# A change to a kernel

A Trainium2 kernel in Tile for eight cores. Each change is traced through the code before it is run; then its result is given, and at the end why.

## The inputs

From the reference program:

~~~python
D_MODEL = 1024
BATCH = 1
SEQ = 1024
DEPTH = 1
CHUNK = 64
NORM_EPS = 1e-6
MIX_WIDTH = D_MODEL
POOL_WIDTH = MIX_WIDTH // 2
POOL_WINDOWS = (2, 4, 8, 16)
POOL_GROUPS = len(POOL_WINDOWS)
POOL_GROUP_DIM = POOL_WIDTH // POOL_GROUPS
GDN_HEAD_DIM = 128
GDN_WIDTH = MIX_WIDTH - POOL_WIDTH
GDN_HEADS = GDN_WIDTH // GDN_HEAD_DIM
CONV_WIDTH = 4
SPLIT_POINTS = (POOL_WIDTH, POOL_WIDTH + GDN_WIDTH, POOL_WIDTH + 2 * GDN_WIDTH, POOL_WIDTH + 3 * GDN_WIDTH, POOL_WIDTH + 4 * GDN_WIDTH, POOL_WIDTH + 4 * GDN_WIDTH + GDN_HEADS)
IN_PROJ_COLS = POOL_WIDTH + 4 * GDN_WIDTH + 2 * GDN_HEADS
PEER_HEADS = 8
PEER_N_KEYS = 128
PEER_N_EXPERTS = PEER_N_KEYS * PEER_N_KEYS
PEER_QUERY_DIM = 256
PEER_HALF = PEER_QUERY_DIM // 2
PEER_TOPK = 16
PEER_TOKEN_BLOCK = 128
kernel_name = "hybrid_pool_gdn_peer_block"
~~~

The reference program's inputs, by name, type and shape, before any split over the cores:

~~~text
x: bfloat16 [1, 1024, 1024]
norm_mix_gain: bfloat16 [1, 1024]
w_in: bfloat16 [1, 1024, 2568]
conv_w: bfloat16 [1, 4, 1536]
a_log: bfloat16 [1, 4]
dt_bias: bfloat16 [1, 4]
gdn_out_gain: bfloat16 [1, 128]
w_pool: bfloat16 [1, 4, 128, 128]
b_pool: bfloat16 [1, 4, 128]
pool_scale: bfloat16 [1, 512]
w_out: bfloat16 [1, 1024, 1024]
norm_ffn_gain: bfloat16 [1, 1024]
peer_w_query: bfloat16 [1, 1024, 2048]
peer_sub_keys_1: bfloat16 [1, 8, 128, 128]
peer_sub_keys_2: bfloat16 [1, 8, 128, 128]
peer_expert_u: bfloat16 [1, 16384, 1024]
peer_expert_v: bfloat16 [1, 16384, 1024]
norm_final_gain: bfloat16 [1024]
~~~

## The kernel

This version passes the check below. Parts that the changes do not touch are left out, as marked.

~~~python
import numpy as np
import concourse.bass as bass
from concourse import mybir
F32 = mybir.dt.float32
F32R = mybir.dt.float32r
BF = mybir.dt.bfloat16
I32 = mybir.dt.int32
A = mybir.AluOpType
AF = mybir.ActivationFunctionType
AX = mybir.AxisListType
GRP = [list(range(8))]
P = 128
EPS = 1e-6
BIG = 1.0e9
WINS = (2, 4, 8, 16)
NC_CAND = 50
def input_shard_spec():
    sh = ("core_a", "core_b", "hbm")
    return {"peer_expert_u": (None, sh, None), "peer_expert_v": (None, sh, None)}
def _tailconsts():
    p = np.arange(P)
    pad = np.zeros((P, 136), np.float32)
    pad[p, 8 + 8 * (p % 16)] = 1.0
    blk = (p[:, None] // 8 == p[None, :] // 8).astype(np.float32)
    sel = (p[:, None] == p[None, :] % 8).astype(np.float32)
    return np.concatenate([pad, blk, sel], axis=1)
def _percore():
    out = np.zeros((8, 65), np.float32)
    for r in range(8):
        pos = r * P + np.arange(16)
        for g, w in enumerate(WINS):
            out[r, g * 16:(g + 1) * 16] = 1.0 / np.minimum(pos + 1, w)
        out[r, 64] = 0.0 if r == 0 else 1.0
    return out
def kernel(tc, ins, outs):
    nc = tc.nc
    V, S, PE, G, SY = nc.vector, nc.scalar, nc.tensor, nc.gpsimd, nc.sync
# ... lines 38 to 45 left out
    def psA(name="pa"):
        return ps.tile([P, 512], F32, name=name, tag="A", bufs=2)
    def psB(name="pb"):
        return ps.tile([P, 1024], BF, name=name, tag="BU", bufs=2)
    def psU(name="pu"):
        return ps.tile([P, 1024], BF, name=name, tag="BU", bufs=2)
    def psC(name="pc"):
        return ps.tile([P, 512], F32, name=name, tag="C", bufs=2)
    def psF(name="pf"):
        return ps.tile([P, 512], F32, name=name, tag="F", bufs=2)
    xr = pp.tile([P, 1024], BF, name="xr")
    front = tc.sbuf_pool(name="front", bufs=1)
    fp = front.__enter__()
    xh = fp.tile([16, 1024], BF, name="xh", tag="wideb", bufs=1)
    prm = fp.tile([56, P], BF, name="prm")
    prm2 = fp.tile([8, P], BF, name="prm2")
    pct = fp.tile([P, 4, 16], F32, name="pct")
    mask = fp.tile([16, 1], F32, name="mask")
    gvec = fp.tile([P, 8], BF, name="gvec")
    ogain = fp.tile([P, P], BF, name="ogain")
    w_ba = fp.tile([P, 8, 8], BF, name="w_ba")
    S.preload_act_table_set("natural_log_exp_and_others")
    SY.dma_start(out=xr[:], in_=x2[bass.ds(pid * P, P), :])
    SY.dma_start(out=xh[:], in_=x2[bass.ds(((pid + 7) % 8) * P + 112, 16), :])
    S.dma_start(out=prm[48:56, :], in_=ins["norm_mix_gain"][0].rearrange("(k c) -> k c", c=P))
    S.dma_start(out=mask[:], in_=pc_d[bass.ds(pid, 1), 64:65].rearrange("o f -> (o f)").partition_broadcast(16))
    S.dma_start(out=prm[0:48, :], in_=ins["conv_w"][0].rearrange("j (t c) -> (j t) c", c=P))
    iof = fp.tile([P, P], F32, name="iof", tag="rdgt", bufs=2)
# ... lines 74 to 80 left out
    def wslot(name):
        return pp.tile([P, 8, 512], BF, name=name, tag="wslot", bufs=6)
    def uaslot(name):
        return pp.tile([P, 4, 1024], BF, name=name, tag="ua", bufs=5)
    def agbuf(name):
        return pp.tile([P, 8, 1024], BF, name=name, tag="ag", bufs=1)
    wk, wv, wq, wp_, wz = (wslot(n) for n in ("w_k", "w_v", "w_q", "w_p", "w_z"))
    un = []
    def load_un(n, gate=None):
        for e in range(len(un), len(un) + n):
            t = fp.tile([P, 1024], BF, name="un", tag="un", bufs=NUN)
            if gate is not None:
                G.tensor_copy(t[0:1, 0:1], gate)
            SY.dma_start(out=t[:], in_=ins["peer_expert_u"][0, e * P:(e + 1) * P, :])
            un.append(t)
    def load_w(t, c0, parts=1):
        if parts == 2:
            for i in range(2):
                if i == 1:
                    SY.dma_start(out=w_ba[:], in_=w_in[:, 2560:2568].rearrange("(k p) c -> p k c", p=P))
                SY.dma_start(out=t[:, :, i * 256:(i + 1) * 256], in_=w_in[:, c0 + i * 256:c0 + (i + 1) * 256].rearrange("(k p) c -> p k c", p=P))
            return
        SY.dma_start(out=t[:], in_=w_in[:, c0:c0 + 512].rearrange("(k p) c -> p k c", p=P))
    wout = []
    def load_wout(i, gate=None):
        t = wslot("wout")
        tv_ = t[:].rearrange("p a b -> p (a b)").rearrange("p (k c) -> p k c", k=4)
        if gate is not None:
            G.tensor_copy(tv_[0:1, 0, 0:1], gate)
        SY.dma_start(out=tv_, in_=ins["w_out"][0, i * 512:(i + 1) * 512, :].rearrange("(k p) c -> p k c", p=P))
        wout.append(tv_)
    wqry = []
    def load_wqry(i, gate=None):
        t = wslot("wqry")
        if gate is not None:
            G.tensor_copy(t[0:1, 0, 0:1], gate)
        SY.dma_start(out=t[:], in_=ins["peer_w_query"][0, :, i * 512:(i + 1) * 512].rearrange("(k p) c -> p k c", p=P))
        wqry.append(t)
    NUN = 8
    load_w(wk, 1024, 2)
# ... lines 121 to 124 left out
    wpool = fp.tile([P, 4, P], BF, name="wpool")
    SY.dma_start(out=wpool[:], in_=ins["w_pool"][0].rearrange("g c d -> c g d"))
    load_wout(0)
    load_un(4)
    gffn = pp.tile([P, 1024], BF, name="gffn")
    SY.dma_start(out=gffn[:], in_=ins["norm_ffn_gain"][0].partition_broadcast(P))
    NT = 144
    ENG = mybir.EngineType
    man = tc.manual_schedule(engines={ENG.PE, ENG.DVE, ENG.Activation})
    man.__enter__()
    ident = pp.tile([P, P], BF, name="ident")
    V.tensor_scalar(out=ident[:], in0=iof[:], scalar1=0.0, scalar2=None, op0=A.is_equal)
    ident_f = fp.tile([P, P], F32, name="ident_f")
    V.tensor_scalar(out=ident_f[:], in0=iof[:], scalar1=0.0, scalar2=None, op0=A.is_equal)
    tri_f = fp.tile([P, P], F32, name="tri_f")
    V.tensor_scalar(out=tri_f[:], in0=iof[:], scalar1=0.0, scalar2=None, op0=A.is_ge)
    maskL = fp.tile([P, P], BF, name="maskL", tag="msk", bufs=1)
    V.tensor_scalar(out=maskL[:], in0=iof[:], scalar1=0.0, scalar2=BIG, op0=A.is_ge, op1=A.mult)
    maskU = fp.tile([P, P], BF, name="maskU")
    V.tensor_scalar(out=maskU[:], in0=iof[:], scalar1=0.0, scalar2=-BIG, op0=A.is_lt, op1=A.mult)
    ones = fp.tile([P, P], F32, name="ones")
    V.memset(ones[:], 1.0)
    nhalf = pp.tile([P, 8], F32, name="nhalf")
    V.memset(nhalf[:], -0.5)
    epsc = pp.tile([P, 1], F32, name="epsc")
    V.memset(epsc[:], EPS)
    onec = pp.tile([P, 1], F32, name="onec")
    V.memset(onec[:], 1.0)
    def rsq(dst, src, n, eps, eng=G):
        eng.tensor_scalar(out=dst, in0=src, scalar1=eps, scalar2=None, op0=A.add)
        G.tensor_tensor(out=dst, in0=dst, in1=nhalf[:, 0:n], op=A.pow)
    def rsq_act(dst, src):
        S.activation(out=dst, in_=src, func=AF.Ln, bias=epsc[0:dst.shape[0], :])
        S.activation(out=dst, in_=dst, func=AF.Exp, scale=-0.5)
    def spin(n):
        sp = psF("spin")
        for _ in range(n):
            PE.matmul(sp[:].rearrange("p (a b) -> p a b", a=4), lhsT=ident[:], rhs=ident[:].unsqueeze(1).to_broadcast([P, 4, P]), start=True, stop=True)
    spin(5)
    sqj = fp.tile([P, 1024], BF, name="sqj", tag="fv", bufs=1)
    rcol = fp.tile([P, 1], F32, name="rcol")
    rhal = fp.tile([16, 1], F32, name="rhal")
    V.tensor_scalar(out=xh[:], in0=xh[:], scalar1=mask[:], scalar2=None, op0=A.mult)
    S.activation(out=sqj[:], in_=xr[:], func=AF.Square, scale=1.0 / 32, accum_out=rcol[:])
    rsq_act(rcol[:], rcol[:])
    S.activation(out=sqj[0:16, :], in_=xh[:], func=AF.Square, scale=1.0 / 32, accum_out=rhal[:])
    rsq_act(rhal[:], rhal[:])
    prmT_ps = ps.tile([P, 1024], BF, name="prmtp", tag="F", bufs=2)
    PE.transpose(prmT_ps[:, 0:56], prm[:], ident[0:56, 0:56])
    prmT = fp.tile([P, 56], F32, name="prmT")
    V.tensor_copy(prmT[:], prmT_ps[:, 0:56])
    def convw(j, t):
        return prmT[:, j * 12 + t:j * 12 + t + 1]
    diag = fp.tile([P, 12, 4, P], BF, name="diag")
    def mkdiag(t0, eng, n=4):
        for t in range(t0, t0 + n):
            for j in range(4):
                if eng is S:
                    S.activation(out=diag[:, t, j, :], in_=ident[:], func=AF.Copy, scale=convw(j, t))
                else:
                    eng.tensor_scalar(out=diag[:, t, j, :], in0=ident[:], scalar1=convw(j, t), scalar2=None, op0=A.mult)
    mkdiag(7, G, 1)
    mkdiag(6, G, 1)
    xT = fp.tile([P, 8, NT], BF, name="xT")
# ... lines 189 to 199 left out
    rdg = fp.tile([P, NT], F32, name="rdg", tag="rdgt", bufs=2)
    V.tensor_scalar(out=rdg[:, 0:P], in0=ident_f[:], scalar1=rcol[:], scalar2=None, op0=A.mult)
    V.tensor_scalar(out=rdg[0:16, P:NT], in0=ident_f[0:16, 0:16], scalar1=rhal[:], scalar2=None, op0=A.mult)
    rbc = fp.tile([P, NT], F32, name="rbc")
    raw = fp.tile([P, 12, 132], BF, name="raw")
    def proj_tile(w, c, acc, i):
        for k in range(8):
            PE.matmul(acc[:, i * 132:(i + 1) * 132], lhsT=w[:, k, c * P:(c + 1) * P], rhs=xT[:, k, 12:NT], start=(k == 0), stop=(k == 7))
    def proj_evac(t0, b2, acc):
        V.tensor_tensor(out=raw[:, t0 + b2 * 2:t0 + b2 * 2 + 2, :], in0=acc[:, 0:264].rearrange("p (a t) -> p a t", a=2),
                        in1=rbc[:, 12:NT].unsqueeze(1).to_broadcast([P, 2, 132]), op=A.mult)
    def conv_mm(cps, t0, cs):
        for c in cs:
            for j in range(4):
                PE.matmul(cps[:, c * P:(c + 1) * P], lhsT=raw[:, t0 + c, 1 + j:1 + j + P], rhs=diag[:, t0 + c, j, :], start=(j == 0), stop=(j == 3))
    silu = {}
    def silu_tanh(nm, cps):
        th_ = fp.tile([P, 4, P], F32, name="th_" + nm, tag="fth", bufs=1)
        s_ = fp.tile([P, 4, P], BF, name="s_" + nm)
        cv = cps[:].rearrange("p (h d) -> p h d", h=4)
        S.activation(out=th_[:], in_=cv, func=AF.Tanh, scale=0.5)
        silu[nm] = s_
        return lambda: V.scalar_tensor_tensor(out=s_[:], in0=th_[:], scalar=1.0, in1=cv, op0=A.add, op1=A.mult)
    def silu_evac(nm, cps):
        silu_tanh(nm, cps)()
    def bc(t, n=4):
        return t.unsqueeze(2).to_broadcast([P, n, P])
    def mm4(out_ps, lhs, rhs, start=True, stop=True):
        for h in range(4):
            PE.matmul(out_ps[:, h * P:(h + 1) * P], lhsT=lhs[:, h, :], rhs=rhs[:, h, :], start=start, stop=stop)
    def v4(t):
        return t[:].rearrange("p (h d) -> p h d", h=4)
    def sscale(dst, src, cols):
        for h in range(4):
            S.activation(out=dst[:, h, :], in_=src[:, h, :], func=AF.Copy, scale=cols[:, h:h + 1])
    def mask_mm(acc, m):
        PE.matmul(acc[:].rearrange("p (a b) -> p a b", a=4), lhsT=ident[:], rhs=m[:].unsqueeze(1).to_broadcast([P, 4, P]), start=True, stop=False, skip_group_check=True)
    def gcum_mm(acc):
        for h in range(4):
            PE.matmul(acc[:, h * P:(h + 1) * P], lhsT=gbc[:, h, :], rhs=tri_f[:], start=False, stop=True, skip_group_check=True)
    sml = {}
    def small(name, n=4):
        sml[name] = fp.tile([P, n], F32, name=name)
        return sml[name]
# ... lines 244 to 249 left out
    gbc = fp.tile([P, 4, P], F32, name="gbc")
    mkdiag(4, S, 2)
    S.activation(out=ea[:], in_=gvec[:, 0:4], func=AF.Exp)
# ... lines 253 to 269 left out
    S.activation(out=ab8[:], in_=ab8[:], func=AF.Exp, scale=-1.0)
    S.activation(out=ab8[:], in_=ab8[:], func=AF.Ln, bias=onec[:])
# ... lines 272 to 274 left out
    GB = psC("GB")
# ... lines 276 to 291 left out
    DB = fp.tile([P, 4, P], F32, name="DB", tag="fdb", bufs=1)
    DTI = fp.tile([P, 4, P], F32, name="DTI")
    for h in range(4):
        S.activation(out=DB[:, h, :], in_=GB[:, h * P:(h + 1) * P], func=AF.Exp, bias=gcb[:, h:h + 1], scale=-1.0)
# ... lines 296 to 298 left out
    kT = fp.tile([P, 4, P], BF, name="kT")
# ... lines 300 to 303 left out
    sq = fp.tile([P, 4, P], BF, name="sq_", tag="sqb", bufs=1)
# ... lines 305 to 318 left out
        S.activation(out=dst[:], in_=src, func=AF.Exp)
    def nb(name):
        return fp.tile([P, 2, 2, P], BF, name=name, tag=name, bufs=2)
    Ps = [nb("Pm0"), nb("Pm1")]
    XTs = [fp.tile([P, 2, P], BF, name="XT%d" % g, tag="XT%d" % g, bufs=2) for g in range(2)]
# ... lines 324 to 333 left out
    XT = fp.tile([P, 4, P], BF, name="XT")
    uT = [uaslot("uT") for _ in range(4)]
    unext = [0]
    def u_tile(mode, psf=None):
        i = unext[0]
        unext[0] += 1
        dst = uT[i // 4][:, i % 4, :]
        tpu = (psf or psU)()
        for k in range(8):
            PE.transpose(tpu[:, k * P:(k + 1) * P], un[i][:, k * P:(k + 1) * P], ident[:])
        def ev():
            if mode == "S":
                S.copy(dst, tpu[:])
            elif mode == "V":
                V.tensor_copy(dst, tpu[:])
            else:
                V.tensor_copy(dst[:, 0:576], tpu[:, 0:576])
                S.copy(dst[:, 576:1024], tpu[:, 576:1024])
        return ev
    cdI = fp.tile([P, 4, P], BF, name="cdI")
    rw = fp.tile([P, 4, P], BF, name="rw")
    kd = fp.tile([P, 4, P], BF, name="kd")
    vb = fp.tile([P, 4, P], BF, name="vb", tag="bvb", bufs=1)
    ident2 = fp.tile([P, P], BF, name="ident2", tag="msk", bufs=1)
# ... lines 358 to 364 left out
    pT = fp.tile([P, 4, NT], F32, name="pT")
    fl = {}
    def pool_tile(g):
        if g % 2 == 0:
            fl["pp"] = psF("pps")
        acc, i = fl["pp"], g % 2
        for k in range(8):
            PE.matmul(acc[:, i * NT:(i + 1) * NT], lhsT=wp_[:, k, g * P:(g + 1) * P], rhs=xT[:, k, :], start=(k == 0), stop=(k == 7))
    def pool_evac(b2):
        V.tensor_tensor(out=pT[:, b2 * 2:b2 * 2 + 2, :], in0=fl["pp"][:, 0:2 * NT].rearrange("p (a t) -> p a t", a=2),
                        in1=rbc[:].unsqueeze(1).to_broadcast([P, 2, NT]), op=A.mult)
# ... lines 376 to 390 left out
    def apply_mm(g, nP):
        xp = psC("xp")
        old = XTs[g]
        for h in range(2):
            if g == 1:
                PE.matmul(xp[:, h * P:(h + 1) * P], lhsT=ident[:], rhs=old[:, h, :], start=True, stop=False)
            PE.matmul(xp[:, h * P:(h + 1) * P], lhsT=nP[:, 0, h, :], rhs=old[:, h, :], start=(g == 0), stop=True)
        return xp
    def apply_ev(g, xp, last):
        xv = xp[:, 0:256].rearrange("p (h d) -> p h d", h=2)
        old = XTs[g]
        if last:
            dst = XT[:, g * 2:g * 2 + 2, :]
        else:
            XTs[g] = fp.tile([P, 2, P], BF, name="XTn", tag="XT%d" % g, bufs=2)
            dst = XTs[g][:]
        if g == 0:
            V.tensor_tensor(out=dst, in0=xv, in1=old[:], op=A.add)
        else:
            S.copy(dst, xv)
# ... lines 411 to 435 left out
    for lev in range(6):
        last = lev == 5
        cur, nxt, xps = list(Ps), [None, None], []
        for g in range(2):
            if not last:
                nxt[g] = square(g, lev == 4)
            xps.append(apply_mm(g, cur[g]))
        for g in range(2):
            apply_ev(g, xps[g], last)
# ... lines 445 to 447 left out
    wn = fp.tile([P, 4, P], BF, name="wn")
    uu = fp.tile([P, 4, P], BF, name="uu")
    MN = fp.tile([P, 2, 4, P], BF, name="MN")
    def pair(lhs, rhs, dst, tile_fn):
        for g in range(2):
            acc = tile_fn("pair")
            for h in range(2):
                PE.matmul(acc[:, h * P:(h + 1) * P], lhsT=lhs[:, g * 2 + h, :], rhs=rhs[:, g * 2 + h, :], start=True, stop=True)
            (V.tensor_copy if g == 0 else S.copy)(dst[:, g * 2:g * 2 + 2], acc[:, 0:256].rearrange("p (h d) -> p h d", h=2))
# ... lines 457 to 461 left out
        PE.matmul(mps[:, h * P:(h + 1) * P], lhsT=wn[:, h, :], rhs=kd[:, h, :], start=False, stop=True, skip_group_check=True)
    V.tensor_copy(MN[:, 0], v4(mps))
    nps = psC("nps")
    mm4(nps, kd, uu)
    S.copy(MN[:, 1], v4(nps))
    ag1 = agbuf("ag1")
    with tc.collective(replica_groups=GRP, shared_outs=[ag1[:]], sems=1) as cc:
        cc.remote_dma_broadcast_einops(ag1[:], MN[:].rearrange("p a h d -> p (a h d)"), remote_sem=cc.sems[0], repeat="R p f -> S p R f")
        cc.wait_inc(cc.sems[0], 16, acquire=[ag1[:]])
    Sall = uaslot("Sall")[:].rearrange("p a (b h d) -> p (a b) h d", b=2, h=4)
    V.memset(Sall[:, 0], 0.0)
    qa0 = psF("qp")
    proj_tile(wq, 0, qa0, 0)
    proj_tile(wq, 1, qa0, 1)
    proj_evac(0, 0, qa0)
    qa1 = psA("qp")
    proj_tile(wq, 2, qa1, 0)
    proj_tile(wq, 3, qa1, 1)
    proj_evac(0, 1, qa1)
    pool_tile(0)
    pool_tile(1)
    pool_evac(0)
    cq = psF("convq")
    conv_mm(cq, 0, range(4))
    silu_evac("q", cq)
    q4 = silu["q"]
    pool_tile(2)
    pool_tile(3)
    pool_evac(1)
    GB2 = psC("GB2")
    mask_mm(GB2, maskU)
    gcum_mm(GB2)
    p2ps = psU()
    PE.transpose(p2ps[:, 0:8], prm2[:], ident[0:8, 0:8])
    prm2T = fp.tile([P, 8], F32, name="prm2T")
    V.tensor_copy(prm2T[:], p2ps[:, 0:8])
    V.tensor_tensor(out=prm2T[:, 0:4], in0=prm2T[:, 0:4], in1=prm2T[:, 4:8], op=A.mult)
    w1 = fp.tile([P, 4, NT], F32, name="w1")
    w2 = fp.tile([P, 4, NT], F32, name="w2")
    G.tensor_tensor(out=w1[:, :, 1:NT], in0=pT[:, :, 1:NT], in1=pT[:, :, 0:NT - 1], op=A.add)
    G.tensor_tensor(out=w2[:, 1:4, 3:NT], in0=w1[:, 1:4, 3:NT], in1=w1[:, 1:4, 1:NT - 2], op=A.add)
    G.tensor_tensor(out=w1[:, 2:4, 7:NT], in0=w2[:, 2:4, 7:NT], in1=w2[:, 2:4, 3:NT - 4], op=A.add)
    G.tensor_tensor(out=w2[:, 3:4, 15:NT], in0=w1[:, 3:4, 15:NT], in1=w1[:, 3:4, 7:NT - 8], op=A.add)
    qd = fp.tile([P, 4, P], BF, name="qd")
    qT = fp.tile([P, 4, P], BF, name="qT")
    zps = psF("zps")
    def z_mm(k0):
        for k in range(k0, k0 + 4):
            PE.matmul(zps[:], lhsT=xT[:, k, 16:NT], rhs=wz[:, k, :], start=(k == 0), stop=(k == 7))
    tp = psB()
    for h in range(4):
        PE.transpose(tp[:, h * P:(h + 1) * P], q4[:, h, :], ident[:])
    S.copy(qT[:], tp[:, 0:512].rearrange("p (h d) -> p h d", h=4))
    for h in range(4):
        S.activation(out=DTI[:, h, :], in_=GB2[:, h * P:(h + 1) * P], func=AF.Exp, bias=ngc[:, h:h + 1])
    sscale(qd, q4, egc)
    z_mm(0)
    qk = psA("qk")
    mm4(qk, kT, qT)
    z_mm(4)
    qkT = fp.tile([P, 4, P], BF, name="qkT")
    V.tensor_tensor(out=qkT[:], in0=v4(qk), in1=DTI[:], op=A.mult)
    RT = fp.tile([P, 4, P], BF, name="RT")
    dT = fp.tile([P, 4, P], BF, name="dT")
    tmpd = fp.tile([P, 4, 16], F32, name="tmpd")
    def pool_diff(gs):
        for g in gs:
            src = (w1, w2, w1, w2)[g]
            V.tensor_tensor(out=tmpd[:, g, :], in0=src[:, g, 16:32], in1=pct[:, g, :], op=A.mult)
            V.scalar_tensor_tensor(out=dT[:, g, 16:P], in0=src[:, g, 32:NT], scalar=1.0 / WINS[g], in1=pT[:, g, 32:NT], op0=A.mult, op1=A.subtract)
    gz = fp.tile([P, 4, P], F32, name="gz", tag="fdb", bufs=1)
    zr = fp.tile([P, 4, P], F32, name="zr", tag="fv", bufs=1)
    sq2 = fp.tile([P, 4, P], BF, name="sq2", tag="sqb", bufs=1)
    epq = small("epq")
    G.tensor_scalar(out=ogain[:], in0=ogain[:], scalar1=0.5, scalar2=None, op0=A.mult)
    mixT = fp.tile([P, 8, P], BF, name="mixT")
    hps = [psC("hp0"), psC("hp1")]
    g1 = raw[0:1, 2, 0:1]
    load_wout(1, g1)
    load_un(4, g1)
    def load_unl():
        i = len(un) // 4
        t = wslot("unl")[:].rearrange("p a b -> p (a b)").rearrange("p (e d) -> p e d", e=4)
        G.tensor_copy(t[0:1, 0, 0:1], g1)
        SY.dma_start(out=t, in_=ins["peer_expert_u"][0, i * 512:(i + 1) * 512, :].rearrange("(e p) d -> p e d", p=P))
        un.extend(t[:, e, :] for e in range(4))
    load_unl()
    skn = pp.tile([P, 8, 2, P], BF, name="skn")
    for i in range(4):
        load_wqry(i, g1)
        if i == 1:
            SY.dma_start(out=skn[:, :, 0, :], in_=ins["peer_sub_keys_1"][0].rearrange("h k c -> k h c"))
            SY.dma_start(out=skn[:, :, 1, :], in_=ins["peer_sub_keys_2"][0].rearrange("h k c -> k h c"))
    def hp_pre(half):
        for k in range(4):
            PE.matmul(hps[half][:], lhsT=mixT[:, k, :], rhs=wout[0][:, k, half * 512:(half + 1) * 512], start=(k == 0), stop=False, skip_group_check=True)
    def sq2_(h):
        S.activation(out=sq2[:, h, :], in_=q4[:, h, :], func=AF.Square, accum_out=ssq[:, h:h + 1])
    def chain_fill(n):
        if n == 1:
            pool_diff((0, 1))
            for h in range(3):
                sq2_(h)
        elif n == 2:
            rps = psF("rps")
            for h in range(4):
                PE.matmul(rps[:, h * P:(h + 1) * P], lhsT=qd[:, h, :], rhs=ident[:], start=True, stop=False)
                PE.matmul(rps[:, h * P:(h + 1) * P], lhsT=wn[:, h, :], rhs=qkT[:, h, :], start=False, stop=True)
            pool_diff((2, 3))
            V.tensor_tensor(out=dT[:, :, 0:16], in0=tmpd[:], in1=pT[:, :, 16:32], op=A.subtract)
            S.copy(RT[:], v4(rps))
        elif n == 3:
            S.activation(out=zr[:], in_=zps[:].rearrange("p (h d) -> p h d", h=4), func=AF.Copy, scale=rcol[:])
            sq2_(3)
            G.tensor_scalar(out=epq[:], in0=ssq[:], scalar1=P * EPS, scalar2=4.0 * P * EPS * EPS, op0=A.mult, op1=A.add)
            fl["u"] = u_tile("V")
            fl["y"] = psF("yps")
            for g in range(4):
                PE.matmul(fl["y"][:, g * P:(g + 1) * P], lhsT=wpool[:, g, :], rhs=dT[:, g, :], start=True, stop=True)
            fl["u"]()
        elif n == 4:
            fl["u"] = u_tile("V")
            for g in range(4):
                if g < 2:
                    V.tensor_scalar(out=mixT[:, g, :], in0=fl["y"][:, g * P:(g + 1) * P], scalar1=prm2T[:, 4 + g:5 + g], scalar2=prm2T[:, g:g + 1], op0=A.mult, op1=A.add)
                else:
                    S.activation(out=mixT[:, g, :], in_=fl["y"][:, g * P:(g + 1) * P], func=AF.Identity, scale=prm2T[:, 4 + g:5 + g], bias=prm2T[:, g:g + 1])
        elif n == 5:
            S.activation(out=gz[:], in_=zr[:], func=AF.Tanh, scale=0.5)
            S.preload_act_table_set("natural_log_exp_and_others")
            hp_pre(0)
            fl["u"]()
        else:
            hp_pre(1)
    mn = ag1[:].rearrange("p r (a h d) -> p r a h d", a=2, h=4)
    V.tensor_copy(Sall[:, 1], mn[:, 0, 1])
    for n in range(1, 7):
        sps_ = [psA("sp_"), psA("sp_")]
        PE.matmul(sps_[1][:, 0:256], lhsT=ident[:], rhs=mn[:, n, 1, 2:4, :].rearrange("p h d -> p (h d)"), start=True, stop=False, skip_group_check=True)
        for hp in range(2):
            for hh in range(2):
                h = hp * 2 + hh
                PE.matmul(sps_[hp][:, hh * P:(hh + 1) * P], lhsT=mn[:, n, 0, h, :], rhs=Sall[:, n, h, :], start=(hp == 0), stop=True, skip_group_check=True)
        for hp in range(2):
            dst = Sall[:, n + 1, hp * 2:hp * 2 + 2, :]
            src = sps_[hp][:, 0:256].rearrange("p (h d) -> p h d", h=2)
            if hp == 0:
                V.tensor_tensor(out=dst, in0=src, in1=mn[:, n, 1, 0:2, :], op=A.add)
            else:
                (V.tensor_copy if n == 6 else S.copy)(dst, src)
        chain_fill(n)
    Smine = fp.tile([P, 4, P], BF, name="Smine", tag="bvb", bufs=1)
    V.tensor_copy(Smine[:], Sall.rearrange("p n h d -> p n (h d)")[:, bass.ds(pid, 1), :].rearrange("p o (h d) -> p (o h) d", h=4))
    V.scalar_tensor_tensor(out=gz[:], in0=gz[:], scalar=1.0, in1=zr[:], op0=A.add, op1=A.mult)
    G.tensor_tensor(out=gz[:], in0=gz[:], in1=ogain[:].unsqueeze(1).to_broadcast([P, 4, P]), op=A.mult)
    ops = [psA("ops"), psA("ops")]
    osq = fp.tile([P, 4, P], BF, name="osq", tag="sqb", bufs=1)
    rso = fp.tile([P, 4], F32, name="rso")
    ogz = fp.tile([P, 4, P], F32, name="ogz", tag="fth", bufs=1)
    for h in range(4):
        dst = ops[h // 2][:, (h % 2) * P:(h % 2 + 1) * P]
        PE.matmul(dst, lhsT=qkT[:, h, :], rhs=uu[:, h, :], start=True, stop=False)
        PE.matmul(dst, lhsT=RT[:, h, :], rhs=Smine[:, h, :], start=False, stop=True)
    for h in range(2):
        S.activation(out=osq[:, h, :], in_=ops[0][:, h * P:(h + 1) * P], func=AF.Square, scale=float(P) ** -0.5, accum_out=rso[:, h:h + 1])
    V.tensor_copy(ogz[:, 2:4], ops[1][:, 0:256].rearrange("p (h d) -> p h d", h=2))
    for h in range(2, 4):
        V.scalar_tensor_tensor(out=osq[:, h, :], in0=ogz[:, h, :], scalar=1.0 / P, in1=ogz[:, h, :], op0=A.mult, op1=A.mult, accum_out=rso[:, h:h + 1])
    V.tensor_tensor(out=rso[:], in0=rso[:], in1=epq[:], op=A.add)
    S.activation(out=rso[:], in_=rso[:], func=AF.Ln)
    S.activation(out=rso[:], in_=rso[:], func=AF.Exp, scale=-0.5)
    for g in range(2):
        V.tensor_tensor(out=ogz[:, g * 2:g * 2 + 2], in0=ops[g][:, 0:256].rearrange("p (h d) -> p h d", h=2), in1=gz[:, g * 2:g * 2 + 2], op=A.mult)
    u_ev = [u_tile("V"), u_tile("S")]
    og = fp.tile([P, 4, P], BF, name="og")
    for h in range(4):
        if h == 3:
            S.activation(out=og[:, h, :], in_=ogz[:, h, :], func=AF.Copy, scale=rso[:, h:h + 1])
        else:
            V.tensor_scalar(out=og[:, h, :], in0=ogz[:, h, :], scalar1=rso[:, h:h + 1], scalar2=None, op0=A.mult)
    spin(2)
    tps = [ps.tile([P, 1024], BF, name="ogt", tag="F", bufs=2) for _ in range(2)]
    for h in range(4):
        PE.transpose(tps[h // 2][:, (h % 2) * P:(h % 2 + 1) * P], og[:, h, :], ident[:])
    V.tensor_copy(mixT[:, 4:6, :], tps[0][:, 0:256].rearrange("p (h d) -> p h d", h=2))
    S.copy(mixT[:, 6:8, :], tps[1][:, 0:256].rearrange("p (h d) -> p h d", h=2))
    for ev in u_ev:
        ev()
    hres = pp.tile([P, 1024], F32, name="hres")
    hsq = fp.tile([P, 1024], BF, name="hsq", tag="wideb", bufs=1)
    hg = [fp.tile([P, 512], F32, name="hg0", tag="fdb", bufs=1), fp.tile([P, 512], F32, name="hg1", tag="fv", bufs=1)]
    rh2 = fp.tile([P, 4], F32, name="rh2")
    for i, (c0, c1) in enumerate(((0, 512), (512, 768), (768, 1024))):
        half, o0 = (0, 0) if i == 0 else (1, c0 - 512)
        acc = hps[half][:, o0:o0 + c1 - c0]
        for k in range(4):
            PE.matmul(acc, lhsT=mixT[:, 4 + k, :], rhs=wout[1][:, k, c0:c1], start=False, stop=(k == 3), skip_group_check=True)
    for i, (c0, c1) in enumerate(((0, 512), (512, 768), (768, 1024))):
        half, o0 = (0, 0) if i == 0 else (1, c0 - 512)
        V.tensor_tensor(out=hres[:, c0:c1], in0=hps[half][:, o0:o0 + c1 - c0], in1=xr[:, c0:c1], op=A.add)
        if i < 2:
            S.activation(out=hsq[:, c0:c1], in_=hres[:, c0:c1], func=AF.Square, scale=1.0 / 32, accum_out=rh2[:, i:i + 1])
        else:
            V.scalar_tensor_tensor(out=hsq[:, c0:c1], in0=hres[:, c0:c1], scalar=1.0 / 1024, in1=hres[:, c0:c1], op0=A.mult, op1=A.mult, accum_out=rh2[:, 2:3])
    for half in range(2):
        G.tensor_tensor(out=hg[half][:], in0=hres[:, half * 512:(half + 1) * 512], in1=gffn[:, half * 512:(half + 1) * 512], op=A.mult)
    V.tensor_scalar(out=rh2[:, 3:4], in0=rh2[:, 0:1], scalar1=rh2[:, 1:2], scalar2=EPS, op0=A.add, op1=A.add)
    rh = fp.tile([P, 1], F32, name="rh")
    S.activation(out=rh[:], in_=rh2[:, 2:3], func=AF.Ln, bias=rh2[:, 3:4])
    S.activation(out=rh[:], in_=rh[:], func=AF.Exp, scale=-0.5)
    def psFb():
        return ps.tile([P, 1024], BF, name="puf", tag="A", bufs=2)
    u_ev = [u_tile("V"), u_tile("S"), u_tile("V", psFb), u_tile("S", psFb)]
    hfb = fp.tile([P, 1024], BF, name="hfb")
    hfT = pp.tile([P, 8, P], BF, name="hfT")
    V.tensor_scalar(out=hfb[:, 0:512], in0=hg[0][:], scalar1=rh[:], scalar2=None, op0=A.mult)
    V.tensor_scalar(out=hfb[:, 512:640], in0=hg[1][:, 0:128], scalar1=rh[:], scalar2=None, op0=A.mult)
    S.activation(out=hfb[:, 640:1024], in_=hg[1][:, 128:512], func=AF.Copy, scale=rh[:])
    for half in range(2):
        tp = ps.tile([P, 1024], BF, name="hft", tag="F", bufs=2)
        for k in range(4):
            PE.transpose(tp[:, k * P:(k + 1) * P], hfb[:, half * 512 + k * P:half * 512 + (k + 1) * P], ident[:])
        dst = hfT[:, half * 4:half * 4 + 4, :]
        (V.tensor_copy if half == 0 else S.copy)(dst, tp[:, 0:512].rearrange("p (k t) -> p k t", k=4))
    for ev in u_ev:
        ev()
    assert unext[0] == 8
    man.__exit__(None, None, None)
    front.__exit__(None, None, None)
    psp.__exit__(None, None, None)
    psq = tc.psum_pool(name="ps2", bufs=1, reuse_waits="tile")
    ps2 = psq.__enter__()
    def pbA(name="pa"):
        return ps2.tile([P, 512], F32, name=name, tag="A", bufs=3)
    def pbB(name="pb"):
        return ps2.tile([P, 1024], BF, name=name, tag="B", bufs=1)
    def pbC(name="pc"):
        return ps2.tile([P, 512], F32, name=name, tag="C", bufs=2)
    def pbY(name="py"):
        return ps2.tile([P, P], F32, name=name, tag="Y", bufs=2)
    back = tc.sbuf_pool(name="back", bufs=1, reuse_waits="tile")
    bp = back.__enter__()
    ag2 = agbuf("ag2")
    with tc.collective(replica_groups=GRP, shared_outs=[ag2[:]], sems=1) as cc:
        cc.remote_dma_broadcast_einops(ag2[:], hfT[:].rearrange("p k t -> p (k t)"), remote_sem=cc.sems[0], repeat="R p f -> S p R f")
        cc.wait_inc(cc.sems[0], 16, acquire=[ag2[:]])
    hT = ag2[:].rearrange("p r (k t) -> p r k t", k=8)
    g1 = ag2[0:1, 0, 0:1]
    load_unl()
    hd = nc.dram_tensor("hres_d", [P, 1024], F32)
    for j in range(8):
        SY.dma_start(out=hd[j * 16:(j + 1) * 16, :], in_=hres[j::8, :])
    vw = []
    for i in range(4):
        t = wslot("vw")
        G.tensor_copy(t[0:1, 0, 0:1], ag2[0:1, 0, 0:1])
        SY.dma_start(out=t[:].rearrange("p a b -> p (a b)").rearrange("p (e d) -> p e d", e=4), in_=ins["peer_expert_v"][0, i * 512:(i + 1) * 512, :].rearrange("(e p) d -> p e d", p=P))
        vw.append(t[:].rearrange("p a b -> p (a b)").rearrange("p (e d) -> p e d", e=4))
    ict = bp.tile([P, 912], I32, name="ict", tag="t4", bufs=1)
    lane = ict[:, 0:512]
    code = ict[:, 512:912]
    G.iota(lane, pattern=[[0, 4], [1, P]], base=0, channel_multiplier=0)
    off = 0
    codev = code.rearrange("p (h c) -> p h c", h=8)
    for a in range(8):
        n = 16 // (a + 1)
        G.iota(codev[:, :, off:off + n], pattern=[[0, 8], [1, n]], base=a * 16, channel_multiplier=0)
        off += n
    G.iota(codev[:, :, off:off + 8], pattern=[[0, 8], [16, 8]], base=128, channel_multiplier=0)
    iota16 = bp.tile([P, 16], BF, name="iota16")
    G.iota(iota16[:], pattern=[[1, 16]], base=0, channel_multiplier=0, allow_small_or_imprecise_dtypes=True)
    iotar = bp.tile([P, P, 16], BF, name="iotar")
    G.iota(iotar[:], pattern=[[1, P], [0, 16]], base=0, channel_multiplier=0, allow_small_or_imprecise_dtypes=True)
    skT = bp.tile([P, 16, P], F32R, name="skT", tag="w8", bufs=2)
    sc = bp.tile([P, 16, P], F32, name="sc", tag="w8", bufs=2)
    def sub_keys(b8):
        tp = pbB()
        for i in range(8):
            r = b8 * 8 + i
            PE.transpose(tp[:, i * P:(i + 1) * P], skn[:, r // 2, r % 2, :], ident[:])
        V.tensor_copy(skT[:, b8 * 8:(b8 + 1) * 8, :], tp[:].rearrange("p (k t) -> p k t", k=8))
    def queries(b4):
        acc = pbC("qps")
        for i in range(4):
            for k in range(8):
                PE.matmul(acc[:, i * P:(i + 1) * P], lhsT=wqry[b4][:, k, i * P:(i + 1) * P], rhs=hfT[:, k, :], start=(k == 0), stop=(k == 7))
        qTs = bp.tile([P, 4, P], F32R, name="qTs", tag="qTs", bufs=2)
        S.copy(qTs[:], acc[:].rearrange("p (a t) -> p a t", a=4))
        return qTs
    def scores(b4, qTs):
        sps = pbA("sps")
        for i in range(4):
            r = b4 * 4 + i
            PE.matmul(sps[:, i * P:(i + 1) * P], lhsT=qTs[:, i, :], rhs=skT[:, r, :], start=True, stop=True)
        V.scalar_tensor_tensor(out=sc[:, b4 * 4:b4 * 4 + 4, :].rearrange("p a k -> p (a k)").bitcast(I32), in0=sps[:].bitcast(I32),
                               scalar=-128, in1=lane, op0=A.bitwise_and, op1=A.bitwise_or)
    tcst_d = nc.inline_tensor(_tailconsts(), name="tail_tab")
    tcst = bp.tile([P, 392], F32, name="tcst")
    G.tensor_copy(tcst[0:1, 0:1], ag2[0:1, 0, 0:1])
    SY.dma_start(out=tcst[:], in_=tcst_d[:, :])
    blk8 = tcst[:, 136:264]
    pad8 = bp.tile([P, 136], BF, name="pad8")
    G.tensor_copy(pad8[:], tcst[:, 0:136])
    gf8 = bp.tile([8, P], BF, name="gf8")
    SY.dma_start(out=gf8[:], in_=ins["norm_final_gain"][:].rearrange("(c d) -> c d", c=8))
    gf8f = bp.tile([8, P], F32, name="gf8f")
    G.tensor_copy(gf8f[:], gf8[:])
    gfin = bp.tile([P, P], F32, name="gfin")
    hpc = bp.tile([P, 8, P], F32, name="hpc", tag="t4", bufs=1)
    SY.dma_start(out=hpc[:], in_=hd[:, :].rearrange("(j a) (c d) -> (a c) j d", a=16, c=8))
    act = []
    def unit(u):
        eg, e, half = u // 8, (u // 2) % 4, u % 2
        if u % 8 == 0:
            act.append(uaslot("act"))
        acc = pbA("act")
        for k in range(8):
            PE.matmul(acc[:].rearrange("p (r t) -> p r t", r=4), lhsT=uT[eg][:, e, k * P:(k + 1) * P], rhs=hT[:, half * 4:half * 4 + 4, k, :], start=(k == 0), stop=(k == 7))
        S.activation(out=act[eg][:, e, half * 512:(half + 1) * 512].rearrange("p (r j a) -> p r a j", r=4, j=8), in_=acc[:].rearrange("p (r a j) -> p r a j", r=4, j=8), func=AF.Gelu)
    grx = []
    def onehots(j):
        t0 = j * 16
        oa = bp.tile([P, P, 16], BF, name="oa", tag="oa", bufs=2)
        ob = bp.tile([P, P, 16], BF, name="ob", tag="ob", bufs=2)
        def bcT(s):
            return selT[:, s, t0:t0 + 16].unsqueeze(1).to_broadcast([P, P, 16])
        V.tensor_tensor(out=oa[:], in0=iotar[:], in1=bcT(0), op=A.is_equal)
        V.tensor_tensor(out=ob[:], in0=iotar[:], in1=bcT(1), op=A.is_equal)
        V.tensor_tensor(out=ob[:], in0=ob[:], in1=bcT(2), op=A.mult)
        gs = bp.tile([P, P, 16], BF, name="gs", tag="gs", bufs=2)
        return oa, ob, gs
    def gate_mm(oh, q4):
        oa, ob, gs = oh
        gp = pbC("gp")
        for tt in range(4):
            t = q4 * 4 + tt
            PE.matmul(gp[:, tt * P:(tt + 1) * P], lhsT=ob[:, :, t], rhs=oa[:, :, t], start=True, stop=True)
        S.copy(gs[:, :, q4 * 4:q4 * 4 + 4].rearrange("p i t -> p t i"), gp[:].rearrange("p (t i) -> p t i", t=4))
    def gate_send(j, oh):
        gs = oh[2]
        if j < 4:
            gr = bp.tile([P, 8, 16, 16], BF, name="gr", tag="gr", bufs=4)[:]
        else:
            if j % 2 == 0:
                grx.append(wslot("grx"))
            gr = grx[-1][:].rearrange("p a b -> p (a b)")[:, (j % 2) * 2048:(j % 2 + 1) * 2048].rearrange("p (r e t) -> p r e t", r=8, e=16)
        with tc.collective(replica_groups=GRP, shared_outs=[gr], sems=1, stream="g") as cc:
            cc.remote_dma_broadcast_einops(gr.rearrange("p r e t -> p r (e t)"), gs[:].rearrange("p (s e) t -> p s (e t)", s=8), remote_sem=cc.sems[0], rearrange="R p S f -> S p R f")
            cc.wait_inc(cc.sems[0], 16, acquire=[gr])
        return gr
    with tc.manual_schedule(engines={ENG.PE, ENG.DVE, ENG.Activation}):
        v16 = bp.tile([P, 16, 16], F32, name="v16")
        def top16(rows):
            for r0 in range(rows.start, rows.stop, 2):
                for r in (r0, r0 + 1):
                    V.max(out=v16[:, r, 0:8], in_=sc[:, r, :])
                for r in (r0, r0 + 1):
                    V.match_replace(out=sc[:, r, :], in_to_replace=v16[:, r, 0:8], in_values=sc[:, r, :], imm_value=-3.0e38)
                for r in (r0, r0 + 1):
                    V.max(out=v16[:, r, 8:16], in_=sc[:, r, :])
        qs = [queries(0)]
        sub_keys(0)
        qs.append(queries(1))
        sub_keys(1)
        scores(0, qs[0])
        top16(range(0, 4))
        u_tile("S", pbB)()
        qs.append(queries(2))
        scores(1, qs[1])
        top16(range(4, 8))
        u_tile("S", pbB)()
        qs.append(queries(3))
        scores(2, qs[2])
        top16(range(8, 12))
        u_tile("S", pbB)()
        unit(0)
        scores(3, qs[3])
        top16(range(12, 16))
        for u in range(1, 5):
            unit(u)
            if u == 2:
                u_tile("S", pbB)()
        v16v = v16[:].rearrange("p (h s) a -> p h s a", s=2)
        ii = bp.tile([P, 16, 16], I32, name="ii")
        V.tensor_scalar(out=ii[:].rearrange("p a b -> p (a b)"), in0=v16[:].rearrange("p a b -> p (a b)").bitcast(I32), scalar1=127, scalar2=None, op0=A.bitwise_and)
        ib = bp.tile([P, 16, 16], BF, name="ib")
        V.tensor_copy(ib[:], ii[:])
        ibv = ib[:].rearrange("p (h s) a -> p h s a", s=2)
        cand = bp.tile([P, 8, NC_CAND], F32, name="cand")
        off = 0
        for a in range(8):
            n = 16 // (a + 1)
            V.tensor_tensor(out=cand[:, :, off:off + n], in0=v16v[:, :, 1, 0:n], in1=v16v[:, :, 0, a:a + 1].to_broadcast([P, 8, n]), op=A.add)
            off += n
        V.tensor_tensor(out=cand[:, :, off:off + 8], in0=v16v[:, :, 0, 8:16], in1=v16v[:, :, 1, 0:1].to_broadcast([P, 8, 8]), op=A.add)
        cf = cand[:].rearrange("p h c -> p (h c)").bitcast(I32)
        V.scalar_tensor_tensor(out=cf, in0=cf, scalar=-256, in1=code, op0=A.bitwise_and, op1=A.bitwise_or)
        t16 = bp.tile([P, 8, 16], F32, name="t16")
        for h0 in range(0, 8, 4):
            for h in range(h0, h0 + 4):
                V.max(out=t16[:, h, 0:8], in_=cand[:, h, :])
            for h in range(h0, h0 + 4):
                V.match_replace(out=cand[:, h, :], in_to_replace=t16[:, h, 0:8], in_values=cand[:, h, :], imm_value=-3.0e38)
            for h in range(h0, h0 + 4):
                V.max(out=t16[:, h, 8:16], in_=cand[:, h, :])
        dx = bp.tile([P, 8, 16], F32, name="dx")
        V.tensor_tensor(out=dx[:], in0=t16[:], in1=t16[:, :, 0:1].to_broadcast([P, 8, 16]), op=A.subtract)
        th = bp.tile([P, 8, 16], F32, name="th")
        S.activation(out=th[:], in_=dx[:], func=AF.Tanh, scale=0.5)
        num = bp.tile([P, 8, 16], F32, name="num")
        V.tensor_scalar(out=num[:], in0=th[:], scalar1=-1.0, scalar2=1.0, op0=A.mult, op1=A.add)
        V.reciprocal(num[:], num[:])
        V.scalar_tensor_tensor(out=num[:], in0=th[:], scalar=1.0, in1=num[:], op0=A.add, op1=A.mult)
        zs = bp.tile([P, 8], F32, name="zs")
        V.reduce_sum(out=zs[:], in_=num[:], axis=AX.X)
        V.reciprocal(zs[:], zs[:])
        sel = bp.tile([P, 3, 8, 16], BF, name="sel")
        V.tensor_tensor(out=sel[:, 2], in0=num[:], in1=zs[:].unsqueeze(2).to_broadcast([P, 8, 16]), op=A.mult)
        for u in range(5, 13):
            unit(u)
        gfp = pbY("gfp")
        PE.matmul(gfp[:, 0:P], lhsT=tcst[0:8, 264:392], rhs=gf8f[:], start=True, stop=True)
        S.copy(gfin, gfp[:, 0:P])
        tb = t16[:].rearrange("p h k -> p (h k)").bitcast(I32)
        abi = bp.tile([P, 2, P], I32, name="abi")
        V.tensor_scalar(out=abi[:, 0, :], in0=tb, scalar1=4, scalar2=15, op0=A.logical_shift_right, op1=A.bitwise_and)
        V.tensor_scalar(out=abi[:, 1, :], in0=tb, scalar1=15, scalar2=None, op0=A.bitwise_and)
        abb = bp.tile([P, 2, 8, 16], BF, name="abb")
        V.tensor_copy(abb[:].rearrange("p s h k -> p s (h k)"), abi[:])
        for s in range(2):
            for hh in range(2):
                h0 = hh * 4
                eq = bp.tile([P, 4, 16, 16], BF, name="eq", tag="eq", bufs=2)
                V.tensor_tensor(out=eq[:], in0=abb[:, s, h0:h0 + 4].unsqueeze(3).to_broadcast([P, 4, 16, 16]),
                                in1=iota16[:].unsqueeze(1).unsqueeze(1).to_broadcast([P, 4, 16, 16]), op=A.is_equal)
                V.tensor_tensor(out=eq[:], in0=eq[:], in1=ibv[:, h0:h0 + 4, s, :].unsqueeze(2).to_broadcast([P, 4, 16, 16]), op=A.mult)
                with nc.allow_low_precision("integers up to 127 are exact"):
                    V.tensor_reduce(out=sel[:, s, h0:h0 + 4], in_=eq[:], axis=AX.X, op=A.add)
        tp = pbB("selT")
        for s in range(3):
            PE.transpose(tp[:, s * P:(s + 1) * P], sel[:, s].rearrange("p h k -> p (h k)"), ident[:])
        selT = bp.tile([P, 3, P], BF, name="selT")
        for s in range(3):
            V.tensor_copy(selT[:, s, :].rearrange("p (j a) -> p a j", j=8), tp[:, s * P:(s + 1) * P].rearrange("p (a j) -> p a j", j=8))
        unit(13)
        unit(14)
        grs, oh = [], onehots(0)
        for j in range(8):
            nxt = onehots(j + 1) if j < 7 else None
            unit(15 + 2 * j)
            if j < 4:
                u_tile("S", pbB)()
            gate_mm(oh, 0)
            gate_mm(oh, 1)
            unit(16 + 2 * j)
            gate_mm(oh, 2)
            gate_mm(oh, 3)
            grs.append(gate_send(j, oh))
            oh = nxt
        unit(31)
        S.preload_act_table_set("natural_log_exp_and_others")
    with tc.manual_schedule(engines={ENG.PE, ENG.DVE, ENG.Activation, ENG.Pool}):
        outv = outs[0][0].rearrange("(p j) d -> j p d", j=8)
        tail = agbuf("tail")
        wjs = {}
        def make_w(j):
            wj = bp.tile([P, 16, P], BF, name="wj", tag="w8", bufs=2)
            for eg in range(4):
                V.tensor_tensor(out=wj[:, eg * 4:eg * 4 + 4, :].rearrange("p e (r t) -> p e r t", r=8),
                                in0=act[eg][:].rearrange("p e (r t) -> p e r t", r=8)[:, :, :, j * 16:j * 16 + 16],
                                in1=grs[j][:, :, eg * 4:eg * 4 + 4, :].rearrange("p r e t -> p e r t"), op=A.mult)
            wjs[j] = wj
        ys, ysl = {}, []
        def reduce1(j):
            y = bp.tile([P, P], F32, name="y", tag="y", bufs=2)
            if j < 7:
                V.tensor_tensor(out=y[:], in0=tail[:, 2 + j % 2, 0:P], in1=hpc[:, j, :], op=A.add)
            else:
                for c in range(4, 8):
                    PE.matmul(ysl[0][:, 0:P], lhsT=pad8[:, 8 - c:136 - c], rhs=tail[:, 6, c * P:(c + 1) * P], start=False, stop=(c == 7))
                V.tensor_tensor(out=y[:], in0=ysl[0][:, 0:P], in1=hpc[:, j, :], op=A.add)
            ysq = bp.tile([P, P], BF, name="ysq", tag="ysq", bufs=2)
            yss = bp.tile([P, 2], F32, name="yss", tag="yss", bufs=2)
            V.scalar_tensor_tensor(out=ysq[:], in0=y[:], scalar=1.0 / 1024, in1=y[:], op0=A.mult, op1=A.mult, accum_out=yss[:, 0:1])
            ys[j] = (y, yss)
        def reduce2(j):
            y, yss = ys[j]
            yms = pbY("yms")
            PE.matmul(yms[:, 0:1], lhsT=blk8, rhs=yss[:, 0:1], start=True, stop=True)
            rsq_act(yss[:, 1:2], yms[:, 0:1])
            yo = bp.tile([P, P], BF, name="yo", tag="yo", bufs=2)
            V.scalar_tensor_tensor(out=yo[:], in0=y[:], scalar=yss[:, 1:2], in1=gfin[:], op0=A.mult, op1=A.mult)
            fin = tail[:, 4 + j % 2, :]
            with tc.collective(replica_groups=GRP, shared_outs=[fin], sems=1, stream="f") as cc:
                cc.remote_dma_broadcast_einops(fin, yo[:], remote_sem=cc.sems[0], repeat="R (a c) f -> S (R a) (c f)", sizes={"a": 16, "c": 8})
                cc.wait_inc(cc.sems[0], 16, acquire=[fin])
            SY.dma_start(out=outv[j], in_=fin)
        make_w(0)
        for j in range(8):
            if j < 7:
                make_w(j + 1)
            part = tail[:, j % 2, :]
            pieces = [(0, 512), (512, 1024)] if j < 7 else [(0, 512), (512, 768), (768, 1024)]
            for pi, (c0, c1) in enumerate(pieces):
                acc = pbA("vps")
                for e in range(16):
                    PE.matmul(acc[:, 0:c1 - c0], lhsT=wjs[j][:, e, :], rhs=vw[e // 4][:, e % 4, c0:c1], start=(e == 0), stop=(e == 15))
                    if j > 0 and pi == 1 and e == 1:
                        reduce1(j - 1)
                    if j > 0 and pi == 1 and e == 7:
                        reduce2(j - 1)
                    if pi == 2 and e == 7:
                        ysl.append(pbY("ysum"))
                        for c in range(4):
                            PE.matmul(ysl[0][:, 0:P], lhsT=pad8[:, 8 - c:136 - c], rhs=tail[:, 6, c * P:(c + 1) * P], start=(c == 0), stop=False)
# ... lines 977 to 994 left out
~~~

## The check

Each version is built for the chip and then run in the instruction-level simulator with its race detector on. The run must end, and the outputs must be finite and agree with the reference within bounds. A version can fail by a data race, a semaphore race, a deadlock, NaN or inf, wrong values, a read of memory that it has not written, or a refusal by the build. The simulator fills memory that was never written with NaN and refuses most reads of bytes that still belong to an earlier tile. Tile gives a tile its slot at its first write; tiles of one tag take their slots in the order in which the code first writes them, while other ready work may be reordered; a deadlock over slots is found when the kernel is built. The race detector takes semaphore waits and drains, with what follows from them, as order. Queue order serves between TensorE's matmuls and transposes, except in the row-tile case below; on another engine it does not order a compute instruction's write after an earlier compute instruction's read, whatever the distance. It also counts as data races, when nothing orders them, two engines on one PSUM bank and 32-partition quadrant, reads included; two matmuls from different row tiles of one tiling mode into one bank and quadrant; and two Pool instructions in which different Q7 cores both read or both write the same 16 partitions, the cores being counted from each operand's start partition. A wait on an engine's compute instruction covers its earlier compute instructions. Most reads of SBUF or PSUM bytes last written under another tensor's name are refused, padding included.

## Change 1, to the kernel above

~~~diff
--- before.py
+++ after.py
@@ -545,9 +545,8 @@
         G.tensor_copy(t[0:1, 0, 0:1], g1)
         SY.dma_start(out=t, in_=ins["peer_expert_u"][0, i * 512:(i + 1) * 512, :].rearrange("(e p) d -> p e d", p=P))
         un.extend(t[:, e, :] for e in range(4))
-    load_unl()
     skn = pp.tile([P, 8, 2, P], BF, name="skn")
-    for i in range(4):
+    for i in range(3):
         load_wqry(i, g1)
         if i == 1:
             SY.dma_start(out=skn[:, :, 0, :], in_=ins["peer_sub_keys_1"][0].rearrange("h k c -> k h c"))
@@ -705,12 +704,12 @@
     with tc.collective(replica_groups=GRP, shared_outs=[ag2[:]], sems=1) as cc:
         cc.remote_dma_broadcast_einops(ag2[:], hfT[:].rearrange("p k t -> p (k t)"), remote_sem=cc.sems[0], repeat="R p f -> S p R f")
         cc.wait_inc(cc.sems[0], 16, acquire=[ag2[:]])
+    load_wqry(3, uT[1][0:1, 3, 576:577])
     hT = ag2[:].rearrange("p r (k t) -> p r k t", k=8)
     g1 = ag2[0:1, 0, 0:1]
     load_unl()
+    load_unl()
     hd = nc.dram_tensor("hres_d", [P, 1024], F32)
-    for j in range(8):
-        SY.dma_start(out=hd[j * 16:(j + 1) * 16, :], in_=hres[j::8, :])
     vw = []
     for i in range(4):
         t = wslot("vw")
@@ -825,22 +824,21 @@
         sub_keys(1)
         scores(0, qs[0])
         top16(range(0, 4))
-        u_tile("S", pbB)()
         qs.append(queries(2))
         scores(1, qs[1])
         top16(range(4, 8))
-        u_tile("S", pbB)()
-        qs.append(queries(3))
+        unit(0)
         scores(2, qs[2])
         top16(range(8, 12))
-        u_tile("S", pbB)()
-        unit(0)
+        unit(1)
+        for j in range(8):
+            S.dma_start(out=hd[j * 16:(j + 1) * 16, :], in_=hres[j::8, :])
+        qs.append(queries(3))
+        unit(2)
         scores(3, qs[3])
         top16(range(12, 16))
-        for u in range(1, 5):
+        for u in range(3, 5):
             unit(u)
-            if u == 2:
-                u_tile("S", pbB)()
         v16v = v16[:].rearrange("p (h s) a -> p h s a", s=2)
         ii = bp.tile([P, 16, 16], I32, name="ii")
         V.tensor_scalar(out=ii[:].rearrange("p a b -> p (a b)"), in0=v16[:].rearrange("p a b -> p (a b)").bitcast(I32), scalar1=127, scalar2=None, op0=A.bitwise_and)
@@ -879,6 +877,8 @@
         V.tensor_tensor(out=sel[:, 2], in0=num[:], in1=zs[:].unsqueeze(2).to_broadcast([P, 8, 16]), op=A.mult)
         for u in range(5, 13):
             unit(u)
+            if u >= 9:
+                u_tile("S", pbB)()
         gfp = pbY("gfp")
         PE.matmul(gfp[:, 0:P], lhsT=tcst[0:8, 264:392], rhs=gf8f[:], start=True, stop=True)
         S.copy(gfin, gfp[:, 0:P])
~~~

### Trace

1. The diff, hunk by hunk.
- Hunk 1: drops the front `load_unl()` and `load_wqry(3, g1)`. Touches tag "wslot" (6 slots), lists `un` and `wqry`.
- Hunk 2: after `ag2`, adds `load_wqry(3, uT[1][0:1, 3, 576:577])` and a second `load_unl()`; removes the eight SY stores `hres` -> `hd`.
- Hunk 3: removes four `u_tile("S", pbB)()`; moves units 0 to 2 and `queries(3)`; adds eight `S.dma_start(out=hd[...], in_=hres[j::8, :])` between `unit(1)` and `queries(3)`. Touches PSUM tags A, B, C, tag "ua", tag "qTs", DRAM `hd`.
- Hunk 4: `u_tile("S", pbB)()` after units 9 to 12.

2. Do the "wslot" tiles still find slots? First writes: five projection weights and wout0 make 1 to 6; wout1 is 7, wqry0 to wqry2 are 8 to 10, wqry3 is 11, the two `unl` are 12 and 13, vw0 to vw3 are 14 to 17, grx0 and grx1 are 18 and 19. Taking the oldest slot each time, 11 takes w_z (last read by `z_mm(4)`), 12 takes wout0 (`hp_pre(1)`), 13 takes wout1 (the output projection), 14 to 17 take wqry0 to wqry3 (`queries(0)` to `queries(3)`). grx0, at j = 4, takes tile 12, read by u_tiles 8 to 11 at units 9 to 12. grx1, at j = 6, takes tile 13, read at j = 0 to 3. Every last reader precedes its successor's first read in the code, and the successors' writes stand on queues that are not manual here, so this rotation by itself is not circular.

3. Are the indices of `un` right? The front puts entries 0 to 7 in `un`, and `assert unext[0] == 8` needs eight front u_tiles: two in `chain_fill`, two, then four. The first `load_unl()` sees `len(un) // 4` = 2 and loads rows 1024 to 1535; the second sees 3 and loads 1536 to 2047. The closure's `g1` is `ag2[0:1, 0, 0:1]` by then. `wqry` is appended in order 0, 1, 2, 3, so `wqry[3]` exists before `queries(3)` is traced. The lists agree.

4. Who writes the new gate, `uT[1][0:1, 3, 576:577]`? u_tile index 7 has `i // 4` = 1 and `i % 4` = 3; it is the last of the four `u_ev`, mode "S", and its `S.copy(dst, tpu[:])` fills all 1024 columns before `man.__exit__`. The reader is a Pool `tensor_copy` from SBUF to SBUF, which Pool may do. The bytes are written under that name, and the edge is an ordinary read after write.

5. Tag "ua" has five slots, and its order changes. First writes: Sall, uT0, uT1, act0 at `unit(0)`, act1 at `unit(8)`, uT2 at u = 9, uT3 at j = 0, act2 at `unit(16)`, act3 at `unit(24)`. The first five fill the slots. uT2 takes Sall's, released by the copy into `Smine`; uT3 takes uT0's, free after `unit(7)`; act2 takes uT1's, free after `unit(15)`; act3 takes uT2's, free after `unit(23)`. `unit(16)` reads u_tile 8, made at u = 9, and `unit(24)` reads u_tile 12, made at j = 0. All readers follow their writers.

6. The PSUM order under manual schedule. Tag A (3 buffers): scores 0, scores 1, unit 0, scores 2 (needs the vector evacuation of scores 0), unit 1 (needs scores 1), unit 2 (needs the Gelu of unit 0), scores 3 (needs scores 2). Each releasing instruction stands earlier on its engine. Tag B (1 buffer): at u = 9 to 12 PE issues the unit, then eight transposes; ScalarE issues Gelu, then the copy, so transpose set n + 1 waits on copy n, which comes earlier. "qTs" (2 buffers): `queries(3)` reuses the tile of `queries(1)`, read by `scores(1)`, which is earlier on PE. No ring forms here.

7. Now `hd`. Its old writers stood just after `nc.dram_tensor("hres_d", ...)`; the new ones stand inside the manual block, between `unit(1)` and `queries(3)`. The reader has not moved: `SY.dma_start(out=hpc[:], in_=hd[:, :].rearrange(...))` stands after `gfin` and before `act = []`, ahead of the manual block. In traced order the read of `hd` now comes before all eight writes. For j = 0 the write covers rows 0 to 15, for j = 3 rows 48 to 63, for j = 7 rows 112 to 127; the read covers all 128 rows, so each write overlaps it.

8. Which edge is recorded? Dependencies follow the order of tracing: the former pair was write then read, and now it is read then write. Each `S.dma_start` into `hd` must therefore wait for the `hpc` load, and nothing makes the load wait for the stores. Could accesses to `hd` go untracked? The old pair was two DMAs from SY, and the Trainium skill (DMA: Bandwidth & Descriptors) states that DMAs through one queue are not ordered unless the first one's completion semaphore is awaited. The passing version therefore needed a tracked edge on `hd`.

9. When can the `hpc` load issue? `hpc = bp.tile([P, 8, P], F32, name="hpc", tag="t4", bufs=1)` shares its single slot with `ict`. `ict` holds `lane` and `code` and is written first by the iotas. Its last readers are `scores(3)`, through `in1=lane`, and the later `V.scalar_tensor_tensor(out=cf, ..., in1=code, ...)`. The `hpc` load needs the slot at its first write, so it comes after the `cf` instruction.

10. What does the `cf` instruction need? `cand` is built from `v16v` across all heads, hence from `top16(range(12, 16))`, hence from `scores(3, qs[3])`. The matmuls of `scores(3)` read `qTs` from `queries(3)`, written by `S.copy(qTs[:], ...)`. The block is `tc.manual_schedule(engines={ENG.PE, ENG.DVE, ENG.Activation})`, so the Activation queue keeps code order: Gelu of unit 0, Gelu of unit 1, eight `S.dma_start`, then the copy for `queries(3)`.

11. Joining these: `S.dma_start` j = 0 waits for the `hpc` read (step 8); that waits for the `ict` slot (step 9); that waits for `cf`, for `scores(3)`, for the ScalarE copy; and the copy stands behind `S.dma_start` j = 0 (step 10). The ring closes at the first trip and involves only one core's instructions. Even `lane` alone closes it, since `scores(3)` reads `ict`.

12. Could the ring open by letting the DMA issue outside Activation order? Then the `hpc` load would still run before the stores, and `hd` would be read with no byte written, giving NaN. That variant also fails, differently. Lines 977 to 994 are left out; they come after this point and cannot undo the ring.

13. Weighing: slots, indices, gate and PSUM order hold. The inversion of `hd` against `hpc` is certain on every schedule, and with the "t4" slot and the fixed Activation order it should be met first as a cycle that stops the build. The fallback is a read of unwritten DRAM. The forecast is a deadlock.

Verdict before the run: it deadlocks (chance of passing: 4 in 100).

### Result

The version deadlocked.

~~~text
concourse.bass_interp.DeadlockException: Deadlock detected!
Tile hpc_1226 (needed by I-1227, InstDMACopy from kernel.py::770) is waiting for a slot of tag 't4' of pool 'back' (bufs=1); all of that tag's slots are held by ict_1199.
If the tiles on a line above must be live at the same time, raise bufs= for their tag or give some of them another tag.
Core 0, ins I-1431, InstDMACopy from kernel.py::835 deadlocked waiting for instruction I-1227, InstDMACopy from kernel.py::770 to complete in instruction I-1431
Core 0, ins I-1432, InstDMACopy from kernel.py::835 deadlocked waiting for instruction I-1227, InstDMACopy from kernel.py::770 to complete in instruction I-1432
Core 0, ins I-1432, InstDMACopy from kernel.py::835 deadlocked waiting for instruction I-1431, InstDMACopy from kernel.py::835 to start in instruction I-1432
Core 0, ins I-1433, InstDMACopy from kernel.py::835 deadlocked waiting for instruction I-1432, InstDMACopy from kernel.py::835 to start in instruction I-1433
Core 0, ins I-1436, InstDMACopy from kernel.py::835 deadlocked waiting for instruction I-1227, InstDMACopy from /
~~~

## Trying a fix

Steps 8 to 11 of the trace found this: hpc_1226 needs ict_1199's "t4" slot, and stores I-1431, I-1432 and I-1436 wait for load I-1227. The cut message omits the ScalarE link. The `hpc` load must be traced after the stores; moving it keeps them on Activation.

~~~diff
--- before.py
+++ after.py
@@ -768,5 +768,4 @@
     gfin = bp.tile([P, P], F32, name="gfin")
     hpc = bp.tile([P, 8, P], F32, name="hpc", tag="t4", bufs=1)
-    SY.dma_start(out=hpc[:], in_=hd[:, :].rearrange("(j a) (c d) -> (a c) j d", a=16, c=8))
     act = []
     def unit(u):
@@ -834,4 +833,5 @@
         for j in range(8):
             S.dma_start(out=hd[j * 16:(j + 1) * 16, :], in_=hres[j::8, :])
+        SY.dma_start(out=hpc[:], in_=hd[:, :].rearrange("(j a) (c d) -> (a c) j d", a=16, c=8))
         qs.append(queries(3))
         unit(2)
~~~

For data the stores now wait only for `hres`, so Activation reaches the copy of `queries(3)` and `cf` can release `ict`. The load then waits for eight written row groups and the slot, long before `reduce1` reads `hpc`. No tile or byte is added. The risk is a second fault hidden by the first, in the "wslot" or "ua" rotation or in the order of the queues that are not manual; the counts of the trace speak against it. Chance of passing: 87 in 100.

The patched version passed the check.

The passing run confirms that tracing the `hpc` load after the eight stores removes the ring, and that no second fault stood behind it; the patched version was not run on a chip. The patch cures the fault and keeps every part of the change, the stores on the Activation queue included. It gives up only a place in traced order that the load could not use before its data existed. The load could also stand further down, after the `cf` instruction that last reads `ict`.

## Why change 1 failed

The deciding rule is that dependencies follow traced order: a read traced before a write of the same bytes makes the write wait. It comes from the code's order, and the message bears it out by showing stores that wait for the load. The one-slot tag "t4" and the fixed Activation order turn that wait into a ring. Before the change, the SY stores were traced ahead of the load, so no store waited for it.

On a chip. The build stops while the instructions are being ordered, so no program exists and nothing reaches a chip.

The trace in hindsight. The forecast was right. Step 7 decided it, by seeing that the `hd` read had not moved while its writers had; steps 8 to 11 completed the ring. The message confirms two links: the stores wait for I-1227, and `hpc` waits for the slot of `ict`. It settles step 8's question whether accesses to `hd` are tracked. The links from `ict` to the copy behind the stores are not printed in the message; they rest on the code, and the pass of the patched version agrees with them. Step 2 rests partly on left-out loads when it gives tile 11 the slot of w_z. Step 12's NaN variant was not run.

To carry over. When a change moves the writes of a DRAM buffer later in the code, check that a load that needs their data is still traced after them. If it is not, the load is ordered before the writes on any schedule and cannot get their data. To see whether the build also deadlocks, follow what the load's tile waits for, such as a one-slot tag, back to the engine queue on which the writes stand.
